# A change to a kernel

A Trainium2 kernel in Tile. Each change is traced through the code before it is run; then its result is given, and at the end why.

## The inputs

From the reference program:

~~~python
D_MODEL = 1024
BATCH = 1
SEQ = 512
DEPTH = 2
CHUNK = 64
Q_BLOCK = 128
RMS_EPS = 1e-6
ROPE_THETA = 500000.0
MLA_ROPE_THETA = 10000.0
MACARON_WEIGHT = 0.5
N_MOD = 9
D_FF = 2816
FOX_HEADS = 8
FOX_HD = 64
FOX_GATE_BIAS = 3.0
DSA_HEADS = 8
DSA_HD = 64
DSA_ROT = DSA_HD // 4
IDX_HEADS = 4
IDX_HD = 64
IDX_ROT = IDX_HD // 4
DSA_TOPK_MAX = 256
MLA_HEADS = 8
MLA_NOPE = 128
MLA_ROPE = 64
MLA_V = 128
MLA_Q_LORA = 384
MLA_KV_LORA = 256
MLA_DOWN = MLA_Q_LORA + MLA_KV_LORA + MLA_ROPE
HYB_SIZES = (FOX_HEADS * FOX_HD, FOX_HEADS * FOX_HD, FOX_HEADS * FOX_HD, FOX_HEADS,
             DSA_HEADS * DSA_HD, DSA_HEADS * DSA_HD, DSA_HEADS * DSA_HD,
             IDX_HEADS * IDX_HD, IDX_HEADS, IDX_HD)
HYB_IN = sum(HYB_SIZES)
HYB_OUT = FOX_HEADS * FOX_HD + DSA_HEADS * DSA_HD
N_EVEN = (DEPTH + 1) // 2
N_ODD = DEPTH // 2
D_FF_2 = 4 * D_MODEL
EPS = 1e-6
NEG_BIG = -1e30
M_HEADS = 4
M_DIM = D_MODEL // 16
M_WIDTH = M_HEADS * M_DIM
M_CONV = 4
M_CHUNK = 128
def setup_inputs(seed=0):
    out = dict(first_inputs(seed))
    for name, value in second_inputs(seed + 1).items():
        if name != "x":
            out[name + "_2"] = value
    return out
def setup_inputs(seed=0):
    import zlib
    import numpy as np
    out = dict(_drawn_inputs(seed))
    spreads = {}
    factors = {'norm_g': 5.083,
     'fox_b_f': 3.504,
     'mla_q_norm': 8.0,
     'mla_kv_norm': 8.0,
     'mlstm_norm_g_2': 8.0,
     'diff_q_norm_g_2': 7.515,
     'diff_k_norm_g_2': 7.57,
     'diff_subln_g_2': 4.37,
     'hgrn_lb_param_2': 3.283,
     'hgrn_norm_g_2': 8.0}
    for name, (base, spread) in spreads.items():
        noise = np.random.default_rng([zlib.crc32(name.encode()), seed]).standard_normal(out[name].shape)
        drawn = base * np.exp(spread * noise) if base else spread * noise
        out[name] = __import__('jax').numpy.asarray(drawn.astype(out[name].dtype))
    for name, factor in factors.items():
        out[name] = (out[name] * factor).astype(out[name].dtype)
    return out
~~~

## The kernel

This version passes the check below. Parts that the changes do not touch are left out, as marked.

~~~python
import math
from collections import deque
from contextlib import ExitStack
import numpy as np
import concourse.bass as bass
import concourse.tile as tile
from concourse import mybir
from concourse._compat import with_exitstack
F32 = mybir.dt.float32
F32R = mybir.dt.float32r
BF16 = mybir.dt.bfloat16
I32 = mybir.dt.int32
# ... lines 13 to 16 left out
PSUM = bass.MemoryType.PSUM
P = 128
S = 512
D = 1024
KD = D // P
NT = S // P
HALF = S // 2
FF = 2816
FF2 = 4096
EPS = 1e-6
# ... lines 27 to 89 left out
        for hi, lo, k0, kn, n in self.parts:
# ... lines 91 to 95 left out
        for hi, lo, k0, kn, n in self.parts:
# ... lines 97 to 101 left out
class Kern:
    def __init__(self, ctx, tc, A, out, upto=None):
        self.tc, self.nc, self.A, self.out, self.upto = tc, tc.nc, A, out, upto
        self.ctx = ctx
# ... lines 106 to 111 left out
        self.ps = pool("ps", space=PSUM)
        self.uid = 0
        self.pend = deque()
# ... lines 115 to 122 left out
    def nm(self, s="t"):
        self.uid += 1
        return f"{s}_{self.uid}"
    def pa(self, tag="a"):
        return self.ps.tile([P, 512], F32, tag=tag, name=self.nm("ps" + tag), bufs={"a": 5, "t": 2, "o": 1}[tag])
    def up_tile(self, tag, shape=(P, KD, S), dt=F32R):
        return self.up.tile(list(shape), dt, tag=tag, name=self.nm(tag))
    def ct(self, shape, dt=F32, name=None):
        return self.cp.tile(shape, dt, name=self.nm(name or "c"), tag=self.nm(name or "ct"))
    def act(self, out, in_, func, **k):
        i = None
        want = TABLE.get(func)
        if want is not None and want != self.table:
            i = self.nc.scalar.preload_act_table_set(want).ins
            for n in self.users:
                self.after(i, n)
            self.table, self.users, self.loader = want, [], i.name
        a = self.nc.scalar.activation(out, in_, func, **k)
        if want is not None:
            self.after(a.ins, self.loader)
            self.users.append(a.ins.name)
        return a
# ... lines 145 to 147 left out
    def add_w(self, key, src, kn, n, pieces=None, gap=False):
        per = max(1, PART // n)
# ... lines 150 to 168 left out
        self.plan.append(dict(kind="w", key=key, k0=0, kn=2 * len(blocks), n=n, src=[
            (2 * b, 2, 0, a.rearrange("(k p) n -> p k n", p=P)) for b, a in enumerate(blocks)]))
# ... lines 171 to 218 left out
    def get(self, key):
        ids = self.keys[key]
        while self.next_split <= ids[-1]:
            assert self._can_split(), (key, self.slots_used)
            self._split()
        w = Weights(0, 0)
        for i in ids:
            e = self.plan[i]
            w.parts.append((e["hi"], e["lo"], e["k0"], e["kn"], e["n"]))
        return w
    def rel(self, key):
        self.slots_used -= len(self.keys[key])
# ... lines 231 to 236 left out
    def flush(self):
        while self.pend:
            self.pend.popleft()()
    def mm(self, out, l, r, start, stop):
        self.nc.tensor.matmul(out, l, r, start=start, stop=stop)
# ... lines 242 to 245 left out
    def tr(self, out, in_):
        p = in_.shape[0]
        self.nc.tensor.transpose(out, in_, self.ident[:p, :p])
    def c(self, name):
        o, n = COLS[name]
        return self.cst[:, o:o + n]
    def ada_done(self, i, j, g, acc, row=False):
# ... lines 253 to 286 left out
        src = self.hT[:, j, half * HALF:(half + 1) * HALF]
# ... lines 288 to 308 left out
    def rstd(self, ps, dim, x, r, t, eps=EPS, dve=False):
        nc = self.nc
        if dve:
            nc.vector.tensor_scalar(x, ps, 1.0 / dim, eps, op0=ALU.mult, op1=ALU.add)
        b = dict(bias=self.eps) if eps else {}
        self.act(r, ps, AF.Ln, scale=1.0 / dim, **b)
        self.act(r, r, AF.Exp, scale=-0.5)
        self.act(t, r, AF.Square)
        if not dve:
            self.act(x, ps, AF.Identity, scale=1.0 / dim, **b)
        nc.vector.tensor_tensor(x, x, t, op=ALU.mult)
        nc.vector.scalar_tensor_tensor(r, x, -3.0, r, op0=ALU.add, op1=ALU.mult)
        return r
    def norm_fin(self, N, half, js=range(KD)):
        with self.tc.high_priority():
            self.norm_fin_(N, half, js)
    def norm_fin_(self, N, half, js):
        nc = self.nc
        assert N["n"][half] == KD
        sl = slice(half * HALF, (half + 1) * HALF)
# ... lines 329 to 349 left out
        for j in js:
            a = N["A"][:, j:j + 1]
            src = self.hT[:, j, sl]
# ... lines 353 to 362 left out
        if N["F"] is not None:
            r1 = nt("rstd")
            self.rstd(ps[:, :HALF], D, nt("nv"), r1, nt("nv"))
            for j in range(KD):
                src = self.hT[:, j, sl]
                nc.vector.scalar_tensor_tensor(src, src, N["F"][:, j:j + 1], r1, op0=ALU.mult, op1=ALU.mult)
    def u(self, k, t0=0, t1=S):
# ... lines 370 to 376 left out
    def proj(self, ps, w, c0, M, t0=0, t1=S, ks=range(KD)):
        for k in ks:
            self.mm3(ps[:M, t0:t1], w.at(k, c0, c0 + M), self.u(k, t0, t1), k == 0, k == KD - 1)
    def proj_tok(self, ps, w, n, t):
        for k in range(KD):
            self.mm3(ps[:, :n], self.u(k, t * P, (t + 1) * P), w.at(k, 0, n), k == 0, k == KD - 1)
    def out_group(self, key, nk, act, G, last, N):
        def run(w, c, dc, t0, t1):
            ps = self.pa("a" if (2 * c + dc) % 3 == 2 else "t")
            for k in range(nk):
                hi, lo = act(k)
                self.mm3(ps[:, t0:t1], w.at(k, dc * P, (dc + 1) * P), (hi[:, t0:t1], lo[:, t0:t1]),
                         k == 0, k == nk - 1)
            j = c * 2 + dc
            self.resid(ps[:, t0:t1], j, t0, t1, G)
            if last and N is not None:
                for half in range(2):
                    if t0 <= half * HALF and (half + 1) * HALF <= t1:
                        self.norm_sq(N, j, half)
            self.tick()
        if not last:
            for c in range(4):
                w = self.get(key + (c,))
                for dc in range(2):
                    yield lambda w=w, c=c, dc=dc: run(w, c, dc, 0, S)
                yield lambda c=c: self.rel(key + (c,))
# ... lines 403 to 410 left out
        for half in range(2):
# ... lines 412 to 420 left out
    def plan_ffn(self, i, jj, ada=()):
        A = self.A
        ada = [(a, k) for a in ada for k in range(KD)]
        st = dict(key=0, done=0)
        def mix():
# ... lines 426 to 430 left out
        for n in range(FF // 256):
# ... lines 432 to 436 left out
            if g is not None:
                f0, G = g * 8, (8, 8, 6)[g]
# ... lines 439 to 444 left out
        for k0 in (0, 4):
# ... lines 446 to 450 left out
    def run_ffn(self, i, jj, N, first=None):
        nc, tc = self.nc, self.tc
        with tc.tile_pool(name=self.nm("ffn"), bufs=1) as ph:
# ... lines 454 to 493 left out
            for n in range(FF // 256):
                unit(n)
                g = {4: 0, 8: 1, 10: 2}.get(n)
                if g is not None:
                    G = self.modv(i, 2 + 6 * jj)
# ... lines 499 to 502 left out
    def plan_mlp(self, l):
        A = self.A
# ... lines 505 to 510 left out
    def run_mlp(self, l, N):
        nc, tc = self.nc, self.tc
        with tc.tile_pool(name=self.nm("mlp"), bufs=1) as ph:
# ... lines 514 to 542 left out
            for n in range(FF2 // 256):
                unit(n)
                g = {4: 0, 8: 1, 12: 2, 15: 3}.get(n)
                if g is not None:
                    last = g == 3
# ... lines 548 to 551 left out
    def rope_tables(self, ph, pos, inv):
# ... lines 553 to 562 left out
        for bits in (8, 8, 8, None):
# ... lines 564 to 569 left out
            nc.vector.scalar_tensor_tensor(ang, n, -cst, ang, op0=ALU.mult, op1=ALU.add)
        lim = 3.1415925
        nc.vector.tensor_scalar(ang, ang, lim, -lim, op0=ALU.min, op1=ALU.max)
        self.act(Sn, ang, AF.Sin)
# ... lines 574 to 587 stand in the diff
        j = 0
        for i, f in enumerate(main):
            f()
            want = (i + 1) * m // n if n else m
            while j < want:
                side[j]()
                self.tick()
                j += 1
        while j < m:
            side[j]()
            self.tick()
            j += 1
    def transposes(self, e, PT, i):
        pt = self.pa("t")
# ... lines 602 to 608 left out
    def head_steps(self, T, soft, v, outrows, after, pb=2, getpt=None):
        st = {}
# ... lines 611 to 620 left out
    def pipeline(self, heads):
        out, prev = [], None
        for s, t, v in heads:
            if prev is None:
                out += [s[0], s[1], s[2], t[0], s[3], t[1]]
            else:
                pt, pv = prev
                out += [s[0], pt[2], s[1], pt[3], pv, s[2], t[0], s[3], t[1]]
            prev = (t, v)
        t, v = prev
        out += [t[2], t[3], v]
        return out
    def softmax(self, T, src, n, scale=1.0):
        nc = self.nc
        m = T("mx", 4, F32, (P, 1))
        nc.vector.tensor_reduce(m, src, op=ALU.max, axis=AX.X, negate=True)
# ... lines 637 to 642 left out
    def split_ps(self, T, ps, tag, bufs, out=None):
        hi, lo = out or (T(tag + "h", bufs, F32R), T(tag + "l", bufs, F32R))
        self.act(hi, ps, AF.Copy)
        self.nc.vector.tensor_tensor(lo, ps, hi.bitcast(F32), op=ALU.subtract)
        return hi, lo
    def plan_hybrid(self):
# ... lines 649 to 659 left out
        wo = self.A["hyb_w_out"][0]
# ... lines 661 to 673 left out
        for half in range(2):
# ... lines 675 to 679 left out
    def tok_groups(self, key, n, dst, c0):
        def g(t):
            if t == 0:
                self._wt = self.get(key)
            ps = self.pa("a")
            self.proj_tok(ps, self._wt, n, t)
            self.act(dst[:, t, c0:c0 + n], ps[:, :n], AF.Copy)
            if t == NT - 1:
                self.rel(key)
            self.tick()
        return [lambda t=t: g(t) for t in range(NT)]
    def chunk_group(self, key, fn):
        def g():
            w = self.get(key)
            ps = self.pa("a")
            self.proj(ps, w, 0, P)
            fn(ps)
            self.rel(key)
            self.tick()
        return g
    def run_hybrid(self, N):
        nc, tc = self.nc, self.tc
        assert not self.bg
        G = self.modv(0, 5)
        with tc.tile_pool(name="hyb", bufs=1) as ph:
# ... lines 705 to 709 left out
            iqs = [T("q", 2), T("k", 2)]
# ... lines 711 to 724 left out
            pt = self.pa("t")
            for t in range(NT):
                self.tr(pt[:, t * P:t * P + 76], sms[:76, t * P:(t + 1) * P])
            iw = T("iw", 1, F32, (P, NT, 4))
            nc.vector.tensor_scalar(iw, pt.rearrange("p (a b) -> p a b", b=P)[:, :, 72:76], 0.5, None, op0=ALU.mult)
            iqT = [T("L", 2), T("L", 2)]
            ikT = T("ik")
            ik2 = T("rs2")
            self.act(ik2[:64], sms[:64], AF.Copy)
# ... lines 734 to 742 stand in the diff
            def score(i, h):
                n = (i + 1) * P
                ps = self.pa("a")
                b = 64 * (h % 2)
                self.mm(ps[:, :n], iqT[h // 2][b:b + 64, i * P:(i + 1) * P], ikT[b:b + 64, :n], True, True)
                r = T("e", 4)
                self.act(r[:, :n], ps[:, :n], AF.Relu, scale=0.125)
# ... lines 750 to 763 left out
            qk = {}
            def fq(p):
                def f(ps):
                    qk["q", p] = T("q", 2)
                    self.act(qk["q", p], ps, AF.Copy, scale=0.125)
                return self.chunk_group(("fq", p), f)
            def fk(p):
                def f(ps):
                    qk["k", p] = T("k", 2)
                    self.act(qk["k", p], ps, AF.Copy)
# ... lines 774 to 780 left out
            mix = {}
            po = {}
# ... lines 783 to 795 left out
            def dsa_soft(h):
                def soft(i):
# ... lines 798 to 801 left out
                    if i == 0:
                        self.mm(ps[:, :n], self.identb, self.chunkb, False, True)
                        src = ps[:, :n]
                    else:
                        L = T("L", 2)
                        nc.vector.tensor_tensor(L[:, :n], ps[:, :n], M[:, i, :n], op=ALU.add)
                        src = L[:, :n]
# ... lines 809 to 812 left out
            def heads(p, soft, v, base):
                res = []
                for hh in range(2):
                    h = 2 * p + hh
                    def rows(hh=hh):
                        if hh == 0:
                            po["o"] = self.pa("o")
                        return po["o"][64 * hh:64 * hh + 64]
                    def after(hh=hh):
                        if hh == 1:
                            mix[base + p] = self.split_ps(T, po["o"], "mix", 6)
# ... lines 824 to 842 stand in the diff
                if p < 3:
                    main = [fq(p + 1), fk(p + 1)]
                    self.weave(main, heads(p, fox_soft, fv, 0))
                else:
                    side = heads(p, fox_soft, fv, 0)
                    k = len(side) // 2
                    for f in side[:k]:
# ... lines 850 to 854 left out
                    self.weave(self.tok_groups(("dv", 0), 256, dvt["v"], 0)
                               + self.tok_groups(("dv", 1), 256, dvt["v"], 256)
                               + [dq(0), dk(0)] + rope_steps(0), side[k:])
            dv = dvt["v"]
            N = N()
            for p in range(4):
                main = []
# ... lines 862 to 882 stand in the diff
        w, r = T("ra")[:n], T("rb")[:n]
        self.act(t, x, AF.Abs)
        self.act(t, t, AF.Exp, scale=-1.0)
        nc.vector.tensor_scalar(w, t, 1.0, None, op0=ALU.add)
        self.act(dst, w, AF.Ln)
        self.act(r, dst, AF.Exp, scale=-1.0)
        nc.vector.scalar_tensor_tensor(t, w, -1.0, t, op0=ALU.add, op1=ALU.subtract)
        nc.vector.tensor_tensor(t, t, r, op=ALU.mult)
        nc.vector.tensor_tensor(dst, dst, t, op=ALU.subtract)
        self.act(t, x, AF.Relu, scale=-1.0)
        nc.vector.tensor_tensor(dst, dst, t, op=ALU.add)
    def plan_mla(self):
        A = self.A
        wd, uq, ukv, wo = A["mla_w_down"][0], A["mla_w_uq"][0], A["mla_w_ukv"][0], A["mla_w_out"][0]
# ... lines 897 to 909 left out
    def run_mla(self, N):
        nc, tc = self.nc, self.tc
        G = self.modv(1, 5)
        with tc.tile_pool(name="mla", bufs=1) as ph:
# ... lines 914 to 921 left out
            def take(j, ps):
# ... lines 923 to 926 left out
                else:
                    sq = T("e", 4)
                    self.act(sq, ps, AF.Square)
                    nc.vector.tensor_tensor(acc, acc, sq, op=ALU.add)
            def apply(js, acc, dim, g):
# ... lines 932 to 938 stand in the diff
                    self.act(ch[:, j, :], v, AF.Copy)
                    nc.vector.tensor_tensor(cl[:, j, :], v, ch[:, j, :].bitcast(F32), op=ALU.subtract)
            for j in range(4):
                take(j, pss[j])
            w2 = self.get(("md", 2))
# ... lines 944 to 950 left out
            krs = T("rs")
            self.act(krs[:64], ps[:64], AF.Copy)
# ... lines 953 to 961 stand in the diff
            hd = {}
            g1 = self.up_tile("uh", (P, 2, 4, S))
            pts = self.up_tile("ul", (P, 2, NT, S), F32)
            def gq(h):
                def f():
                    w = self.get(("uq", h // 2))
                    ps = self.pa("a")
                    sub(ps, w, ((h % 2) * P, (h % 2) * P + P), 3, 0)
                    hd["qn", h] = T("qn", 4)
                    self.act(hd["qn", h], ps, AF.Copy)
                    self.tick()
                return f
            def gqr(p):
                def f():
                    w = self.get(("uq", p))
                    ps = self.pa("a")
                    sub(ps, w, (256, 384), 3, 0)
# ... lines 979 to 984 stand in the diff
            def gk(h):
                def f():
                    w = self.get(("ukv", h // 2))
                    ps = self.pa("a")
                    sub(ps, w, ((h % 2) * 256, (h % 2) * 256 + P), 2, 3)
                    hd["kn", h] = T("kn", 4)
                    nc.vector.tensor_copy(hd["kn", h], ps)
                    self.tick()
                return f
            def gv(p, t):
                def f():
                    w = self.get(("ukv", p))
                    if t == 0:
                        hd["v", p] = T("v", 2, F32, (P, NT, 256))
                    ps = self.pa("a")
                    for k in range(2):
                        self.mm3(ps[:, :256].rearrange("p (a b) -> p a b", b=P),
                                 (ch[:, 3 + k, t * P:(t + 1) * P], cl[:, 3 + k, t * P:(t + 1) * P]),
                                 w.at3(k, P, 256, 2, P), k == 0, k == 1)
                    self.act(hd["v", p][:, t, :], ps[:, :256], AF.Copy)
                    if t == NT - 1:
                        self.rel(("ukv", p))
                    self.tick()
# ... lines 1008 to 1014 stand in the diff
                def f(i):
                    n = (i + 1) * P
                    b = 64 * (h % 2)
                    ps = self.pa("a")
                    self.mm(ps[:, :n], hd["qn", h][:, i * P:n], hd["kn", h][:, :n], True, False)
                    self.mm(ps[:, i * P:n], self.identb, self.chunkb, False, False)
                    self.mm(ps[:, :n], hd["qr", h // 2][b:b + 64, i * P:n], kr[b:b + 64, :n], False, True)
                    e, rc = self.softmax(T, ps[:, :n], n, sc)
                    nc.vector.tensor_scalar(e[:, :n], e[:, :n], rc, None, op0=ALU.mult)
                    return e
                return f
            def heads(p):
                res = []
                for hh in range(2):
                    h = 2 * p + hh
                    def rows():
                        po["o"] = self.pa("o")
                        return po["o"]
                    def after(h=h):
# ... lines 1034 to 1047 stand in the diff
    def plan_mix2(self, l):
        w = self.A["w_in_2"][l]
        cols = lambda a, n: w[:, a:a + n]
        for key, a in (("hq", 2568), ("mq", 0), ("mk", 256), ("hf", 2824)):
            self.add_w((key, l), cols(a, 256), KD, 256)
        self.add_w(("mg", l), None, KD, 36, pieces=[(0, cols(1028, 4)), (32, cols(1024, 4))], gap=True)
        self.add_w(("hi", l), cols(3080, 256), KD, 256)
# ... lines 1055 to 1069 stand in the diff
            cc = slice(c * 256, (c + 1) * 256)
            self.add_rows(("wo2", l, 0, c), 256, [wo[0:256, cc], wo[768:1024, cc]])
        for c in range(4):
            self.add_w(("wo2", l, 1, c), wo[256:768, c * 256:(c + 1) * 256], 4, 256)
    def normblk(self, T, ps, mat, dim, gain, dst):
        nc = self.nc
        sq = T("nq", 2)
        self.act(sq, ps, AF.Square)
        def two():
            p2 = self.pa("t")
            self.mm(p2, self.c(mat), sq, True, True)
            self.rstd(p2, dim, T("ra"), sq, T("rb"))
            nc.vector.scalar_tensor_tensor(dst, ps, gain, sq, op0=ALU.mult, op1=ALU.mult)
        return two
    def split_sb(self, T, y, tags):
        hi, lo = (T(t, 4 if t == "hx" else 1, F32R) for t in tags)
        self.act(hi, y, AF.Copy)
        self.nc.vector.tensor_tensor(lo, y, hi.bitcast(F32), op=ALU.subtract)
        return hi, lo
# ... lines 1089 to 1092 left out
        self.act(t, t, AF.Exp, scale=-1.0)
        self.act(t, t, AF.Ln, bias=1.0)
        self.act(dst, ps, AF.Relu, scale=-1.0)
        nc.vector.tensor_tensor(t, t, dst, op=ALU.add)
        self.act(dst, t, AF.Exp, scale=-1.0)
        if times_x:
            nc.vector.tensor_tensor(dst, dst, ps, op=ALU.mult)
    def run_mix2(self, l, N):
        nc, tc = self.nc, self.tc
        with tc.tile_pool(name=f"mx{l}", bufs=1) as ph:
# ... lines 1103 to 1168 left out
            fx, sp, ig, t0 = T("e", 4)[:4], T("e", 4)[:4], T("e", 4)[:4], T("e", 4)[:4]
# ... lines 1170 to 1172 left out
            nF, g, Mr = fx, ig, t0
# ... lines 1174 to 1177 left out
            gs = T("gh", 1, F32R)
            gf = gs.bitcast(F32)
            nc.gpsimd.memset(gf, 0.0)
            self.act(gs[0:4], g, AF.Copy)
            nc.vector.tensor_tensor(gs[32:36], g, gf[0:4], op=ALU.subtract)
            hv, mv = T("hv", 1, F32, (P, NT, 256)), T("mv", 1, F32, (P, NT, 256))
# ... lines 1184 to 1196 stand in the diff
                    gate[x, c] = T("gate")
                    self.sigmoid(T, ps, gate[x, c], silu)
                return self.chunk_group((x, l, c), f)
            def hgrn(c):
# ... lines 1201 to 1244 left out
                def diag(t):
                    return t[:, 0:512].rearrange("p (t c) -> p t c", c=P)
                def tiles(a, b, sl):
                    ps = self.pa("a")
                    for t in range(NT):
                        self.mm(ps[:, t * P:(t + 1) * P], a[sl, t * P:(t + 1) * P], b[sl, t * P:(t + 1) * P], True, True)
                    return ps.rearrange("p (t c) -> p t c", c=P)
                def start_head(hh):
                    sl = slice(64 * hh, 64 * hh + 64)
                    AT = st["AT", hh] = T("PT", 2, F32, (P, NT * S))
# ... lines 1255 to 1269 left out
                def level(m):
                    d = T("hx", 4)
                    v = lambda t: t.rearrange("p (b m) -> p b m", m=2 * m)
                    B3 = v(B)
                    nc.vector.tensor_tensor(v(d), B3, B3[:, :, m - 1:m].to_broadcast([P, S // (2 * m), 2 * m]), op=ALU.subtract)
                    self.act(d, d, AF.Abs)
                    self.act(d, d, AF.Exp, scale=-1.0)
# ... lines 1277 to 1286 stand in the diff
                        self.mm(out[:, j * P:(j + 1) * P], v(j), AT[:, j * P:(j + 1) * P], j == 0, j == NT - 1)
                        if j < NT - 1:
                            w = (NT - 1 - j) * P
                            self.mm(out[:, (j + 1) * P:], v(j), AT[:, o:o + w], False, False)
                            o += w
                def pv(hh):
# ... lines 1293 to 1295 left out
                    if hh == 1:
                        st["y"] = T("nh")
                        st["n"] = self.normblk(T, po["o"], "blk", 64, self.hng[:, l:l + 1], st["y"])
                def fin():
                    st["n"]()
                    nc.vector.tensor_tensor(st["y"], st["y"], gate["hg", c], op=ALU.mult)
# ... lines 1302 to 1308 stand in the diff
                    b = 64 * (h % 2)
                    n = (i + 1) * P
                    wdt = max(n, 256)
                    pg = self.pa("a")
                    self.mm(pg[:, :wdt], self.sel8[:, h:h + 1].to_broadcast([P, P]), gs[:, :wdt], True, False)
                    self.mm(pg[:, i * P:n], self.identb, self.causal, False, True)
# ... lines 1315 to 1326 left out
            def mlstm(p):
                res, st = [], {}
                for hh in range(2):
                    h = 2 * p + hh
                    def rows(hh=hh):
                        if hh == 0:
                            po["o"] = self.pa("o")
                        return po["o"][64 * hh:64 * hh + 64]
                    def after(hh=hh):
# ... lines 1336 to 1362 stand in the diff
                    es = []
                    for c in range(2):
                        b = 64 * c
                        ps = self.pa("a")
                        self.mm(ps[:, :n], qk["aq", h][b:b + 64, i * P:n], qk["ak", h][b:b + 64, :n], True, False)
                        self.mm(ps[:, i * P:n], self.identb, self.causal, False, True)
# ... lines 1369 to 1375 left out
            av = {}
            def diff(hs):
                res = []
                for h in hs:
                    def rows():
                        po["o"] = self.pa("o")
# ... lines 1382 to 1402 stand in the diff
        nc, tc, A = self.nc, self.tc, self.A
        dma = nc.sync.dma_start
        self.cst = self.ct([P, KEEP], name="cst")
        self.lv = {m: self.ct([P, P], U8, name="lv") for m in LEVELS}
# ... lines 1407 to 1410 left out
        self.hT = self.ct([P, KD, S], name="hT")
        self.mods = self.ct([P, 18, KD], name="mods")
        self.ropeC, self.ropeS = self.ct([P, S], name="rC"), self.ct([P, S], name="rS")
# ... lines 1414 to 1421 left out
        self.lp = tc.tile_pool(name="late", bufs=1)
        ph = self.lp.__enter__()
        sp = tc.tile_pool(name="start", bufs=1)
# ... lines 1425 to 1428 left out
        st = [ph.tile([P, P], F32, name=f"st{i}", tag=f"st{i}") for i in range(4)]
# ... lines 1430 to 1458 left out
        self.sg, self.qg, self.kg = VB[:, 113:115], VB[:, 115:117], VB[:, 117:119]
        self.mng, self.hng = VB[:, 119:121], VB[:, 121:123]
        self.conv = VC
        def rows_t(s_, V, a, b):
            pt = self.pa("t")
# ... lines 1464 to 1469 left out
        for t_ in range(NT):
            for g in range(2):
                pt = self.pa("a")
# ... lines 1473 to 1476 left out
        for half in range(2):
# ... lines 1478 to 1494 left out
        for js in ((), range(4)):
# ... lines 1496 to 1503 left out
        T = {}
# ... lines 1505 to 1580 left out
    def rope_again(self, pos, inv):
        nc, tc = self.nc, self.tc
        with tc.tile_pool(name=self.nm("rp"), bufs=1) as ph:
            p = ph.tile([P, S], F32, name=self.nm("pos"))
            if pos:
                i = ph.tile([P, S], I32, name=self.nm("posi"))
                nc.scalar.dma_start(i, self.A["positions"].to_broadcast([P, S]))
                nc.vector.tensor_copy(p, i)
            else:
                nc.gpsimd.iota(p, pattern=[[1, S]], base=0, channel_multiplier=0, allow_small_or_imprecise_dtypes=True)
            self.rope_tables(ph, p, self.c(inv))
    def store(self):
        nc, tc = self.nc, self.tc
        with tc.tile_pool(name="st", bufs=1) as ph:
            for half in range(2):
                for g in range(2):
                    for t in (2 * half, 2 * half + 1):
                        o = ph.tile([P, 512], F32, tag="o", name=self.nm("o"), bufs=8)
                        pt = self.pa("a")
                        for k in range(4):
                            self.tr(pt[:, k * P:(k + 1) * P], self.hT[:, g * 4 + k, t * P:(t + 1) * P])
                        (nc.vector.tensor_copy if t % 2 else lambda a, b: self.act(a, b, AF.Copy))(o, pt)
                        nc.sync.dma_start(self.out[0, t * P:(t + 1) * P, g * 512:(g + 1) * 512], o)
    def run(self):
        steps = self.upto
        stages = ["ffn00", "hyb", "ffn01", "ffn10", "mla", "ffn11", "mix0", "mlp0", "mix1", "mlp1"]
        n = len(stages) if steps is None else steps
        on = lambda s: stages.index(s) < n
        self.plan_ffn(0, 0, [(0, 2), (0, 4), (0, 3), (0, 5), (0, 7), (0, 6), (0, 8)])
        if on("hyb"):
# ... lines 1611 to 1644 left out
            if on("mix0"):
                pass
        for l in range(2):
            if on(f"mix{l}"):
                self.run_mix2(l, nxt(f"mlp{l}", lambda l=l: self.norm_begin(self.n2[l])))
            if on(f"mlp{l}"):
                self.run_mlp(l, nxt("mix1", lambda: self.norm_begin(self.n1[1])) if l == 0 else (lambda: None))
        self.flush()
        self.store()
INS = ['x', 'c', 'positions', 'ada_w', 'ada_b', 'norm_g', 'ffn_w_gate', 'ffn_w_up', 'ffn_w_down', 'hyb_w_in',
       'fox_b_f', 'hyb_w_out', 'mla_w_down', 'mla_q_norm', 'mla_kv_norm', 'mla_w_uq', 'mla_w_ukv', 'mla_w_out',
       'final_g', 'norm1_g_2', 'w_in_2', 'mlstm_conv_w_2', 'mlstm_gate_b_2', 'mlstm_norm_g_2', 'diff_q_norm_g_2',
       'diff_k_norm_g_2', 'diff_lambda_2', 'diff_subln_g_2', 'hgrn_lb_param_2', 'hgrn_norm_g_2', 'w_out_2',
       'norm2_g_2', 'w_up_2', 'w_down_2']
@with_exitstack
def tile_block(ctx: ExitStack, tc, A, out, upto=None):
    Kern(ctx, tc, A, out, upto).run()
def kernel(**inputs):
# ... lines 1663 to 1666 left out
    for name in INS:
        a = np.ascontiguousarray(inputs[name])
        arrays[f"in_{name}_dram"] = a
        A[name] = nc.dram_tensor(f"in_{name}_dram", a.shape, mybir.dt.from_np(a.dtype), kind="ExternalInput").ap()
    arrays["in_const_dram"] = CONST
    A["const"] = nc.dram_tensor("in_const_dram", CONST.shape, F32, kind="ExternalInput").ap()
# ... lines 1673 to 1677 left out
~~~

## The check

Each version is built for the chip and then run in the instruction-level simulator with its race detector on. The run must end, and the outputs must be finite and agree with the reference within bounds. A version can fail by a data race, a semaphore race, a deadlock, NaN or inf, wrong values, a read of memory that it has not written, or a refusal by the build. The simulator fills memory that was never written with NaN and refuses most reads of bytes that still belong to an earlier tile. Tile gives a tile its slot at its first write; tiles of one tag take their slots in the order in which the code first writes them, while other ready work may be reordered; a deadlock over slots is found when the kernel is built.

## Change 1, to the kernel above

~~~diff
--- before.py
+++ after.py
@@ -574,14 +574,15 @@
         self.act(n, ang, AF.Sin, scale=0.5)
         self.act(n, n, AF.Square)
         nc.vector.tensor_scalar(C, n, -2.0, 1.0, op0=ALU.mult, op1=ALU.add)
-    def rope(self, T, src, dst, rot):
+    def rope(self, src, dst, rot):
         nc = self.nc
-        ps = self.pa("a")
-        a, b = T("ra"), T("rb")
-        nc.vector.tensor_tensor(b, src, self.ropeS, op=ALU.mult)
-        self.mm(ps, self.c(rot), b, True, True)
-        nc.gpsimd.tensor_tensor(a, src, self.ropeC, op=ALU.mult)
-        nc.vector.tensor_tensor(dst, ps, a, op=ALU.add)
+        nc.vector.tensor_tensor(dst, src, self.ropeS, op=ALU.mult)
+        nc.gpsimd.tensor_tensor(src, src, self.ropeC, op=ALU.mult)
+        def two():
+            ps = self.pa("a")
+            self.mm(ps, self.c(rot), dst, True, True)
+            nc.vector.tensor_tensor(dst, ps, src, op=ALU.add)
+        return two
     def weave(self, main, side):
         main, side = list(main), list(side)
         n, m = len(main), len(side)
@@ -734,9 +735,10 @@
             self.act(ik2[64:], sms[:64], AF.Copy)
             fv = T("fv", 1, F32, (P, NT, 512))
             main = self.tok_groups(("fv", 0), 256, fv, 0)
-            self.weave(main, [lambda: self.rope(T, iqs[0], iqT[0], "rot8"),
-                              lambda: self.rope(T, iqs[1], iqT[1], "rot8"),
-                              lambda: self.rope(T, ik2, ikT, "rot8")])
+            rot = []
+            ro = lambda src, dst: lambda: rot.append(self.rope(src, dst, "rot8"))
+            fin = lambda: rot.pop(0)()
+            self.weave(main, [ro(iqs[0], iqT[0]), ro(iqs[1], iqT[1]), fin, ro(ik2, ikT), fin, fin])
             sc = T("dv", 1, F32, (P, NT, S))
             M = T("M", 1, BF16, (P, NT, S))
             mx8 = T("mx8", 1, F32, (P, 8))
@@ -824,19 +826,20 @@
                     res.append(self.head_steps(T, soft(h), lambda j, h=h: v[:, j, h * 64:(h + 1) * 64], rows, after, 1))
                 return self.pipeline(res)
             def rope_steps(p):
-                return [lambda: self.rope(T, qk["dqs", p], qk["dq", p], "rot8"),
-                        lambda: self.rope(T, qk["dks", p], qk["dk", p], "rot8")]
+                return [lambda: qk["dqr", p](), lambda: qk["dkr", p]()]
             def dq(p):
                 def f(ps):
                     qk["dqs", p] = T("rs", 1)
                     self.act(qk["dqs", p], ps, AF.Copy, scale=0.125)
                     qk["dq", p] = T("q", 2)
+                    qk["dqr", p] = self.rope(qk["dqs", p], qk["dq", p], "rot8")
                 return self.chunk_group(("dq", p), f)
             def dk(p):
                 def f(ps):
                     qk["dks", p] = T("rs2", 1)
                     self.act(qk["dks", p], ps, AF.Copy)
                     qk["dk", p] = T("k", 2)
+                    qk["dkr", p] = self.rope(qk["dks", p], qk["dk", p], "rot8")
                 return self.chunk_group(("dk", p), f)
             dvt = {}
             for p in range(4):
@@ -862,21 +865,24 @@
                 if p < 3:
                     main += [dq(p + 1), dk(p + 1)] + rope_steps(p + 1)
                 if p < 2:
-                    main += [lambda c=c: self.wo_tile(("wo", 0, 0), c, lambda k: mix[k], G) for c in (2 * p, 2 * p + 1)]
+                    for c in (2 * p, 2 * p + 1):
+                        main += self.wo_tile(("wo", 0, 0), c, lambda k: mix[k], G)
                 self.weave(main,
                            heads(p, dsa_soft, dv, 4))
             for f in self.out_group(("wo", 0, 1), 4, lambda k: mix[4 + k], G, True, N):
                 f()
     def wo_tile(self, key, c, act, G):
-        w = self.get(key + (c,))
-        for dc in range(2):
+        def run(dc):
+            w = self.get(key + (c,))
             ps = self.pa("t")
             for k in range(4):
                 hi, lo = act(k)
                 self.mm3(ps, w.at(k, dc * P, (dc + 1) * P), (hi, lo), k == 0, k == 3)
             self.resid(ps, c * 2 + dc, 0, S, G)
             self.tick()
-        self.rel(key + (c,))
+            if dc == 1:
+                self.rel(key + (c,))
+        return [lambda: run(0), lambda: run(1)]
     def softplus_neg(self, T, x, t, dst):
         nc = self.nc
         n = x.shape[0]
@@ -932,7 +938,7 @@
                 ps = self.pa("o")
                 self.mm(ps, self.c("ones"), acc, True, True)
                 r = T("rb")
-                self.rstd(ps, dim, T("ra"), r, T("kr"))
+                self.rstd(ps, dim, T("ra"), r, T("e", 4))
                 for j in js:
                     v = T("e", 4)
                     nc.vector.scalar_tensor_tensor(v, cs[j], g[:, j - js[0]:j - js[0] + 1], r, op0=ALU.mult, op1=ALU.mult)
@@ -953,9 +959,9 @@
             self.act(krs[64:], ps[:64], AF.Copy)
             self.rel(("md", 2))
             self.tick()
+            kr = T("kr")
+            krr = self.rope(krs, kr, "rot32")
             apply([3, 4], acck, 256, self.kvg)
-            kr = T("kr")
-            self.rope(T, krs, kr, "rot32")
             def sub(ps, w, cols, ks, j0):
                 for k in range(ks):
                     self.mm3(ps, w.at(k, *cols), (ch[:, j0 + k, :], cl[:, j0 + k, :]), k == 0, k == ks - 1)
@@ -979,6 +985,7 @@
                     hd["qrs", p] = T("rs")
                     self.act(hd["qrs", p], ps, AF.Copy)
                     hd["qr", p] = T("qr", 2)
+                    hd["r", p] = self.rope(hd["qrs", p], hd["qr", p], "rot32")
                     self.rel(("uq", p))
                     self.tick()
                 return f
@@ -1008,7 +1015,7 @@
                 return f
             def groups(p):
                 return ([gq(2 * p), gq(2 * p + 1), gqr(p), gk(2 * p), gk(2 * p + 1),
-                         lambda: self.rope(T, hd["qrs", p], hd["qr", p], "rot32")] + [gv(p, t) for t in range(NT)])
+                         lambda: hd["r", p]()] + [gv(p, t) for t in range(NT)])
             mix, po = {}, {}
             sc = 192.0 ** -0.5
             def soft(h):
@@ -1034,14 +1041,15 @@
                         mix[h] = self.split_ps(T, po["o"], "mix", 4, (g1[:, 0, h], g1[:, 1, h]) if h < 4 else None)
                     res.append(self.head_steps(T, soft(h), lambda j, hh=hh, p=p: hd["v", p][:, j, hh * P:(hh + 1) * P], rows, after, getpt=lambda hh=hh: pts[:, hh]))
                 return self.pipeline(res)
-            for f in groups(0):
+            gs = groups(0)
+            for f in gs[:3] + [krr] + gs[3:]:
                 f()
             N = N()
             for p in range(4):
                 if p < 3:
                     main = groups(p + 1)
                 else:
-                    main = [lambda c=c: self.wo_tile(("wo", 1, 0), c, lambda k: mix[k], G) for c in range(4)]
+                    main = [f for c in range(4) for f in self.wo_tile(("wo", 1, 0), c, lambda k: mix[k], G)]
                 self.weave(main, heads(p))
             for f in self.out_group(("wo", 1, 1), 4, lambda k: mix[4 + k], G, True, N):
                 f()
@@ -1055,15 +1063,15 @@
         qk = lambda h: [self.add_w((x, l, h), cols(a + h * P, P), KD, P) for x, a in (("aq", 1032), ("ak", 1544))]
         one = lambda x, a, c: self.add_w((x, l, c), cols(a + c * P, P), KD, P)
         self.add_w(("mv", l), cols(512, 256), KD, 256)
+        qk(0)
         one("hg", 3336, 0)
-        qk(0)
+        qk(1)
         one("hg", 3336, 1)
-        qk(1)
         one("mo", 768, 0)
         self.add_w(("av", l, 0), cols(2056, 256), KD, 256)
         one("mo", 768, 1)
+        qk(2)
         self.add_w(("av", l, 1), cols(2312, 256), KD, 256)
-        qk(2)
         qk(3)
         wo = self.A["w_out_2"][l]
         for c in range(4):
@@ -1184,13 +1192,6 @@
             for f in self.tok_groups(("hi", l), 256, hv, 0):
                 f()
             mcol = T("mcol", 1, F32, (P, NT, 8))
-            pt = self.pa("t")
-            for t in range(NT):
-                for i, r in enumerate((Mr, sp)):
-                    self.tr(pt[:, t * 8 + 4 * i:t * 8 + 4 * i + 4], r[:, t * P:(t + 1) * P])
-            ptv = pt[:, :32].rearrange("p (a b) -> p a b", b=8)
-            nc.vector.tensor_scalar(mcol[:, :, 0:4], ptv[:, :, 0:4], -1.0, None, op0=ALU.mult)
-            self.act(mcol[:, :, 4:8], ptv[:, :, 4:8], AF.Exp, scale=-1.0)
             mix, po, gate = {}, {}, {}
             def ggate(x, c, silu):
                 def f(ps):
@@ -1277,10 +1278,18 @@
                     z = st["Z"] = T("hx", 4)
                     for x, h in ((k, slice(0, m)), (q, slice(m, 2 * m))):
                         nc.vector.tensor_tensor(v(z)[:, :, h], v(x)[:, :, h], v(d)[:, :, h], op=ALU.mult)
-                def lvmm(m, hh):
-                    z = st["Z"]
-                    ps = tiles(z, z, slice(64 * hh, 64 * hh + 64))
-                    nc.vector.copy_predicated(diag(st["AT", hh]), self.lv[m][:, None, :].to_broadcast([P, NT, P]), ps)
+                def lvmm(m):
+                    z, ps = st["Z"], self.pa("a")
+                    sec = lambda x: x.rearrange("p (b m) -> p b m", m=2 * m)[:, :, m:]
+                    for t in range(NT):
+                        for hh in range(2):
+                            zt = z[64 * hh:64 * hh + 64, t * P:(t + 1) * P]
+                            o = hh * 256 + t * 64
+                            self.mm(ps[:, o:o + 64].rearrange("p (b m) -> p b m", m=m), zt, sec(zt), True, True)
+                    mask = sec(self.lv[m])[:, None].to_broadcast([P, NT, 64 // m, m])
+                    for hh in range(2):
+                        at = st["AT", hh][:, 0:512].rearrange("p (t b m) -> p t b m", t=NT, m=2 * m)[:, :, :, m:]
+                        nc.vector.copy_predicated(at, mask, ps[:, hh * 256:hh * 256 + 256].rearrange("p (t b m) -> p t b m", t=NT, m=m))
                 def pvs(out, v, AT):
                     o = 512
                     for j in range(NT):
@@ -1302,7 +1311,7 @@
                     mix[2 + c] = self.split_sb(T, st["y"], (f"hq{c}", f"hk{c}"))
                 steps = [base, big, lambda: start_head(0), lambda: start_head(1)]
                 for m in LEVELS:
-                    steps += [lambda m=m: level(m), lambda m=m: lvmm(m, 0), lambda m=m: lvmm(m, 1)]
+                    steps += [lambda m=m: level(m), lambda m=m: lvmm(m)]
                 return steps + [lambda: pv(0), lambda: pv(1), fin]
             def ml_soft(h):
                 def soft(i):
@@ -1336,27 +1345,31 @@
                         if hh == 1:
                             st["y"] = T("nh")
                             st["n"] = self.normblk(T, po["o"], "blk", 64, self.mng[:, l:l + 1], st["y"])
+                            self.pend += [lambda: None, fin]
                     res.append(self.head_steps(T, ml_soft(h), lambda j, h=h: mv[:, j, h * 64:(h + 1) * 64], rows, after))
                 def fin():
                     st["n"]()
                     nc.vector.tensor_tensor(st["y"], st["y"], gate["mo", p], op=ALU.mult)
                     mix[p] = self.split_sb(T, st["y"], (f"mqk{p}", f"mqk{2 + p}"))
-                return self.pipeline(res) + [fin]
+                return res
             qk = {}
             def aqk(x, h):
                 st = {}
                 def f(ps):
                     st["y"] = T("as", 2)
                     st["n"] = self.normblk(T, ps, "blk", 64, (self.qg if x == "aq" else self.kg)[:, l:l + 1], st["y"])
+                def r():
+                    qk[x, h] = T(x, 2)
+                    st["r"] = self.rope(st["y"], qk[x, h], "rot8")
                 def g():
                     st["n"]()
-                def r():
-                    qk[x, h] = T(x, 2)
-                    self.rope(T, st["y"], qk[x, h], "rot8")
-                return self.chunk_group((x, l, h), f), g, r
-            def aqks(h):
+                    if h < 2:
+                        r()
+                return self.chunk_group((x, l, h), f), g, lambda: st["r"](), r
+            def aqks(h, *mid):
+                mid = list(mid)
                 q, k = aqk("aq", h), aqk("ak", h)
-                return [q[0], k[0], q[1], k[1], q[2], k[2]]
+                return [q[0], k[0], q[1], k[1]] + mid + [q[3], k[3]] * (h >= 2) + [q[2], k[2]]
             def df_soft(h):
                 def soft(i):
                     n = (i + 1) * P
@@ -1382,21 +1395,47 @@
                         return po["o"]
                     def after(h=h):
                         y = T("nh")
-                        self.normblk(T, po["o"], "ones", 128, self.sg[:, l:l + 1], y)()
-                        mix[4 + h] = self.split_sb(T, y, (("hB0", "hB1"), ("hx", "hx"), ("hq0", "hk0"), ("hq1", "hk1"))[h])
+                        n = self.normblk(T, po["o"], "ones", 128, self.sg[:, l:l + 1], y)
+                        def fin():
+                            n()
+                            mix[4 + h] = self.split_sb(T, y, (("hB0", "hB1"), ("hx", "hx"), ("hq0", "hk0"), ("hq1", "hk1"))[h])
+                        self.pend += [lambda: None, fin]
                     res.append(self.head_steps(T, df_soft(h), lambda j, h=h: av[h // 2][:, j, (h % 2) * P:(h % 2 + 1) * P], rows, after))
-                return self.pipeline(res)
-            self.weave(self.tok_groups(("mv", l), 256, mv, 0) + [ggate("hg", 0, True)] + aqks(0), hgrn(0))
-            self.weave([ggate("hg", 1, True)] + aqks(1), hgrn(1))
+                return res
+            mvs = self.tok_groups(("mv", l), 256, mv, 0)
+            for f in mvs[:2]:
+                f()
+            pt = self.pa("t")
+            for t in range(NT):
+                for i, r in enumerate((Mr, sp)):
+                    self.tr(pt[:, t * 8 + 4 * i:t * 8 + 4 * i + 4], r[:, t * P:(t + 1) * P])
+            ptv = pt[:, :32].rearrange("p (a b) -> p a b", b=8)
+            nc.vector.tensor_scalar(mcol[:, :, 0:4], ptv[:, :, 0:4], -1.0, None, op0=ALU.mult)
+            self.act(mcol[:, :, 4:8], ptv[:, :, 4:8], AF.Exp, scale=-1.0)
+            self.weave(mvs[2:] + aqks(0, ggate("hg", 0, True)), hgrn(0))
+            steps = self.pipeline(mlstm(0) + mlstm(1) + diff([0, 1]))
+            hg = hgrn(1)
+            fin = hg.pop()
+            hg[-1:] = [hg[-1], lambda: self.pend.extend([lambda: None, fin])]
+            side = hg[:-5] + [steps[0], hg[-5], steps[1], hg[-4], steps[2]] + hg[-3:]
+            q0, k0, q1, k1, gg, q2, k2 = aqks(1, ggate("hg", 1, True))
+            no = lambda: None
+            self.weave([q0, no, k0, q1, k1, gg, q2, k2, no], side)
             av[0] = T("hv", 1, F32, (P, NT, 256))
-            self.weave([ggate("mo", 0, False)] + self.tok_groups(("av", l, 0), 256, av[0], 0), mlstm(0))
-            self.weave([ggate("mo", 1, False)] + aqks(2)[:0], mlstm(1))
+            mo = self.tok_groups(("av", l, 0), 256, av[0], 0)
+            self.weave([ggate("mo", 0, False)] + mo, steps[3:22])
+            a2 = aqks(2)
+            self.weave([ggate("mo", 1, False)] + a2[:4], steps[22:41])
             av[1] = T("mv", 1, F32, (P, NT, 256))
-            self.weave(self.tok_groups(("av", l, 1), 256, av[1], 0) + aqks(2), diff([0, 1]))
+            self.weave(self.tok_groups(("av", l, 1), 256, av[1], 0) + a2[4:], steps[41:])
             N = N()
-            wo0 = lambda c: lambda: self.wo_tile(("wo2", l, 0), c, lambda k: mix[k], None)
-            self.weave(aqks(3) + [wo0(c) for c in range(4)], [])
-            self.weave([], diff([2, 3]))
+            wo = [f for c in range(4) for f in self.wo_tile(("wo2", l, 0), c, lambda k: mix[k], None)]
+            a3 = aqks(3)
+            self.weave(a3[:2] + wo[:2] + a3[2:4] + wo[2:4] + a3[4:6] + wo[4:5] + a3[6:], [])
+            self.weave(wo[5:7], self.pipeline(diff([2, 3])))
+            for f in wo[7:]:
+                f()
+            self.flush()
             for f in self.out_group(("wo2", l, 1), 4, lambda k: mix[4 + k], None, True, N):
                 f()
     def start(self):
~~~

### Trace

1. Hunks in order.
 - `rope`: drops temps `ra`/`rb`; stages through `dst`, scales `src` in place on GpSimd, returns `two`, which takes an `a` bank.
 - Hybrid: queue `rot` of three ropes; `dq`/`dk` start the rope; `wo_tile` returns two closures.
 - MLA: `rstd` scratch moves from tag `kr` to `e`; `kr` starts before `apply([3, 4])`; `krr` runs after `gs[:3]`; `wo_tile` list flattened.
 - `plan_mix2`: weight order.
 - mix2: `mcol` moved after `mvs[:2]`; `lvmm` merges both heads into one `a` bank of 256 columns per head; epilogues go to `pend`; one pipeline of six heads, cut at 3, 22, 41; `wo` pieces interleaved.

2. `rope` values. `dst = src*S`, then `src = src*C`, then `ps = rot @ dst`, then `dst = ps + src`. The same sum as before. The GpSimd write to `src` follows VectorE's read of it; Tile tracks that write-after-read. GpSimd touches only SBUF; the PSUM operand is read by VectorE, with one PSUM input. The matmul reads `dst` before the last add overwrites it, a tracked dependency.

3. Hybrid queue: `ro0, ro1, fin, ro2, fin, fin`. The list holds [0], [0,1], [1], [1,2], [2], []. Each `two` runs once, in order. For `dq(p+1)`: tag `q` has two slots; heads(p-1) were emitted whole in the previous weave, so that slot frees. `rs` with one slot: `dqr(p)` is emitted before `dq(p+1)`. Closed by the order `[dq(p + 1), dk(p + 1)] + rope_steps(p + 1)`.

4. `wo_tile`: `run(0)` and `run(1)` both call `self.get(key + (c,))`; `get` rebuilds the parts without touching `slots_used` once split, and `rel` comes only at `dc == 1`. Balanced. The argument `c` is bound per call.

5. MLA `krs = T("rs")` and `hd["qrs", p] = T("rs")`. Emission: `krs` written, rope part one, `apply`, `gs[:3]` with `gqr(0)` writing the next `rs`, then `krr`, which reads `krs`. With one slot the `qrs` copy must wait for an instruction emitted later. Is that a cycle? `krr` needs a matmul on `kr`, one `a` bank (gq0, gq1, gqr, krr are four of five) and an add; none needs `qrs`. Tile may schedule that ready work ahead of the blocked copy, so the printed lines show no cycle. Tag `kr` has no scratch user left; `t` in `e` dies before the `v` tiles are needed.

6. Weight order. Uses: mv, aq0, ak0, hg0, aq1, ak1, hg1, mo0, av0, mo1, aq2, ak2, av1, aq3, ak3, wo. The plan lists `mv, qk(0), hg0, qk(1), hg1, mo0, av0, mo1, qk(2), av1, qk(3)`. They agree.

7. Indices. `pipeline` over six heads gives 6 + 5*9 + 3 = 54 steps. Head 4 (diff 0) begins at 33, its `pv` at 46; head 3's `pv` is 37, before `av[1] = T("mv", ...)` at the cut 41. Diff 0's softmax parts are 33, 35, 38, 40, so `aq` slot 0 is read by emitted code before `a2[4:]` writes `qk["aq", 2]`. `aqks(1, gate)` has seven entries, matching the unpack. `aqks(2)` and `aqks(3)` have eight.

8. `mcol`: `Mr` and `sp` are `e` tiles, all four slots held by `fx, sp, ig, t0`. The move places only `mvs[:2]` before the transposes, which write `mv`. `mcol` is written before `hgrn(0)` and long before `ml_soft`.

9. Late epilogues. Diff 2 writes `hq0`/`hk0`, which hold `mix[2]`, still read by `wo[7]`, emitted later. `wo[7]` needs a `t` bank and ready operands, and nothing of diff 2's split; reordering frees it. For hgrn(1), `self.pend.extend([lambda: None, fin])` is the last side step, so `fin` may be emitted after `ggate("mo", 0, False)`. If tag `gate` has one slot, the new gate waits for `fin`'s read; `fin` runs `rstd` with `T("ra")` and `T("rb")`. Should `sigmoid`'s temporary share one of those tags, a cycle would exist. `T`, the `tick` body and that temporary's tag are left out, so this stays open, not a finding.

10. `lvmm` shapes. For m=32: `sec(zt)` is [64, 2, 32], the output view `ps[:, o:o+64]` [128, 2, 32], `mask` [128, 4, 2, 32], `at` [128, 4, 2, 32]. For m=16: four blocks of 16. `o` = 0, 256, 64, 320, 128, 384, 192, 448: disjoint columns, all 512 of one bank. Values: the level mask selects keys of a block's first half against queries of its second half, consistent with `z` being k then q, so only second-half columns are needed. `start=True` clears bits only; each matmul is a whole group, so data of the other columns stay.

11. `lvmm` placement in the array. `zt = z[64 * hh:64 * hh + 64, ...]` starts at partition 0 for hh=0 and 64 for hh=1. By the TensorE page of the Trainium skill, the row tile follows from where the operands start in SBUF, so the matmuls sit on row tiles 0-63 and 64-127, disjoint row groups. The loop order is t0/h0, t0/h1, t1/h0, ...: neighbours on the PE queue alternate between them, and both write the same `ps`, all 128 partitions, one bank.

12. Does anything order those writes? The PSUM page of the Trainium skill says different row tiles may not access one bank at the same time, that software has to synchronise them, and that two such writes raise a collision at 4 or more fp32 columns; here each has 64. The TensorE page gives such matmuls starts about 4 ns apart, so they overlap. Completing in program order does not prevent simultaneous writes. Tile gives two TensorE instructions on one tile queue order only, which is not enough across row tiles. No wait stands between `self.mm(...)` for hh=0 and hh=1.

13. Comparison with the old lines: `lvmm(m, hh)` called `tiles`, whose `self.pa("a")` gave each head its own bank, all four matmuls on one row tile. The deleted block thus took away the bank separation. MLA's K=128 then K=64 accumulation shares rows, so it is a different case; `score` and the diff softmax take one bank per half.

14. `copy_predicated` itself reads `ps` after all eight matmuls, a tracked cross-engine dependency; both strided views have three free dimensions. No further fault there.

15. Weighing. The row-tile conflict occurs from the first level of hgrn(0) in layer 0 on, with no ordering on any schedule. The possible slot cycle of step 9 would show at build, but rests on unseen lines. Forecast: the run most likely stops on a PSUM bank conflict between the two heads' matmuls in `lvmm`; what remains uncertain is whether the checker sees two PE writes as conflicting, and the slot cycle.

Verdict before the run: it fails with a data race (chance of passing: 36 in 100).

### Result

The version failed with a data race.

~~~text
PsumBankConflict: PSUM bank conflict (core 0): PE WRITE(psa_3303_17536) and the earlier PE WRITE(psa_3303_17536) both use PSUM bank 7, partitions 0-31, and nothing orders them: the earlier instruction is PE instruction #10305 and engine PE is only synchronized with PE instructions through #10272. PSUM collision: two Tensor Engine matmuls from different row tiles (stationary operands at SBUF partitions 0 and 64, tiling mode 64x128) write the same PSUM bank quadrant (partitions 0-127 and 0-127) without ordering. The PE array runs different row tiles of one tiling mode concurrently; on trn2 this is NRT error 1004 (PSUM_COLLISION) at 4 or more fp32 columns per matmul and silently wrong sums at 1-2 columns.
Prior Instruction I-17537 :  PE Matmult wait:S[DVE_49]>=2122 out=[dt.float32@psa_3303_17536_set:[[512, 128], [1, 64]]] in=[dt.float32@hx_3302_17533_set+32:[[512, 64], [64, 2], [1, 32]], dt.float32@hx_3302_17533_set:[[512, 64], [1, 128]]] start_tensor_calc=True stop_tensor_calc=True tile_size=(64, 128) tile_position=(0, 0) 
Current Instruction I-17538 :  PE Matmult out=[dt.float32@psa_3303_17536_set+256:[[512, 128], [1, 64]]] in=[dt.float32@hx_3302_17533_set+32800:[[512, 64], [64, 2], [1, 32]], dt.float32@hx_3302_17533_set+32768:[[512, 64], [1, 128]]] start_tensor_calc=True stop_tensor_calc=True tile_size=(64, 128) tile_position=(64, 0) 
~~~

## Trying a fix

Steps 11 to 13 hold. Prior I-17537 is hh=0, t=0 at tile_position (0, 0) and columns from 0; current I-17538 is hh=1, t=0 at (64, 0) and +256. Both write psa_3303_17536, bank 7. Each head needs its own PSUM tile.

~~~diff
--- before.py
+++ after.py
@@ -1280,15 +1280,15 @@
                         nc.vector.tensor_tensor(v(z)[:, :, h], v(x)[:, :, h], v(d)[:, :, h], op=ALU.mult)
                 def lvmm(m):
-                    z, ps = st["Z"], self.pa("a")
+                    z, ps = st["Z"], [self.pa("a"), self.pa("a")]
                     sec = lambda x: x.rearrange("p (b m) -> p b m", m=2 * m)[:, :, m:]
                     for t in range(NT):
                         for hh in range(2):
                             zt = z[64 * hh:64 * hh + 64, t * P:(t + 1) * P]
-                            o = hh * 256 + t * 64
-                            self.mm(ps[:, o:o + 64].rearrange("p (b m) -> p b m", m=m), zt, sec(zt), True, True)
+                            o = t * 64
+                            self.mm(ps[hh][:, o:o + 64].rearrange("p (b m) -> p b m", m=m), zt, sec(zt), True, True)
                     mask = sec(self.lv[m])[:, None].to_broadcast([P, NT, 64 // m, m])
                     for hh in range(2):
                         at = st["AT", hh][:, 0:512].rearrange("p (t b m) -> p t b m", t=NT, m=2 * m)[:, :, :, m:]
-                        nc.vector.copy_predicated(at, mask, ps[:, hh * 256:hh * 256 + 256].rearrange("p (t b m) -> p t b m", t=NT, m=m))
+                        nc.vector.copy_predicated(at, mask, ps[hh][:, :256].rearrange("p (t b m) -> p t b m", t=NT, m=m))
                 def pvs(out, v, AT):
                     o = 512
~~~

Each bank now receives matmuls from one row tile only, and every level still computes just the second-half columns in one step. The new cost is a second `a` bank: with two held by pending q and k projections, four of five are taken, so a slot deadlock is unlikely. The remaining risk is a fault in the later epilogues or wrong values, which the stop in the first `lvmm` may have hidden. Chance of passing: 80 in 100.

The patched version passed the check.

The passing run confirms the separate banks, enough `a` slots and the later epilogues, for this build and these inputs; the patched version was not run on a chip. The patch cures the fault: it adds no wait, and the heads' matmuls may still overlap. It gives up only the bank shared by both heads, so `lvmm` takes a second `a` tile.

## Why change 1 failed

The deciding rule is on the Trainium skill's PSUM page: software must keep different row tiles from accessing one bank at the same time, and disjoint columns do not help. The fault is real on the chip too, since these matmuls are wide enough for the measured error. Before the change, `tiles` took its own `self.pa("a")` for each head, so a bank held one row tile.

The trace in hindsight. The forecast was right. Steps 11 and 12 decided it, and they hold: row tiles from the operand's start partition, one shared `ps`, queue order only. Step 13 rightly named what protected the earlier version.

Step 9's slot-cycle doubt rested on left-out lines. The patched version keeps that `pend.extend` epilogue and passes, and the failing version was itself built before its run reached the conflict, so the build finds no cycle there. The result also settles step 15's doubt whether two PE writes count as a conflict. Step 15's "first level" rests on the unprinted `LEVELS`; the `[64, 2], [1, 32]` in the message shows m = 32.

To carry over. When a change puts several matmuls into one PSUM bank, check the start partitions of their SBUF operands: slices such as K=64 at partitions 0 and 64 are different row tiles, and disjoint columns with PE queue order do not keep them apart in one bank. If they are of one tiling mode and would write the same bank quadrant, they need separate banks or quadrants, or a synchronisation between them.
